# A change to a kernel

A Trainium2 kernel in Tile for eight cores. Each change is traced through the code before it is run; then its result is given, and at the end why.

## The inputs

From the reference program:

~~~python
D_MODEL = 2048
BATCH = 1
SEQ = 512
DEPTH = 1
GRID_W = 64
CTX_LEN = 256
EPS = 1e-6
N_MOD = 6
M_HEADS = 4
M_HEAD_DIM = 256
M_WIDTH = M_HEADS * M_HEAD_DIM
M_CHUNK = 64
M_GATES = 4 * M_HEADS
M_COLS = 4 * M_WIDTH + M_GATES
CV_WIDTH = D_MODEL - M_WIDTH
CV_KSIZE = 31
CV_COLS = 2 * CV_WIDTH
D_MIX = M_WIDTH + CV_WIDTH
N_COLS = M_COLS + CV_COLS
PEER_HEADS = 8
PEER_NKEYS = 128
PEER_EXPERTS = PEER_NKEYS * PEER_NKEYS
PEER_QDIM = 256
PEER_HALF = PEER_QDIM // 2
PEER_TOPK = 16
PEER_BLOCK = 128
kernel_name = 'hybrid_mlstm_conformer_peer_dit'
_drawn_inputs = setup_float32
def setup_float32(seed: int = 0) -> dict:
    key = jax.random.key(0)
    ks = jax.random.split(key, 24)
    D = D_MODEL
    def nrm(k, shape, s):
        return jax.random.normal(k, shape, jnp.float32) * s
    gate_base = jnp.concatenate([jnp.zeros((M_HEADS,), jnp.float32), jnp.linspace(3.0, 6.0, M_HEADS, dtype=jnp.float32),
                                 jnp.zeros((M_HEADS,), jnp.float32), jnp.linspace(3.0, 6.0, M_HEADS, dtype=jnp.float32)])
    return {
        'x': nrm(ks[0], (BATCH, SEQ, D), 1.0),
        'c': nrm(ks[1], (BATCH, D), 1.0),
        'ctx': nrm(ks[2], (BATCH, CTX_LEN, D), 1.0),
        'c_ctx': nrm(ks[3], (D,), 1.0),
        'w_mod': nrm(ks[4], (DEPTH, D, N_MOD * D), 0.5 * D ** -0.5),
        'b_mod': nrm(ks[5], (DEPTH, N_MOD * D), 0.02),
        'g_mix': 1.0 + nrm(ks[6], (DEPTH, D), 0.02),
        'g_ffn': 1.0 + nrm(ks[7], (DEPTH, D), 0.02),
        'w_in': nrm(ks[8], (DEPTH, D, N_COLS), D ** -0.5),
        'b_gate': gate_base + nrm(ks[9], (DEPTH, M_GATES), 0.1),
        'g_mhn': 1.0 + nrm(ks[10], (DEPTH, M_WIDTH), 0.02),
        'conv_w': nrm(ks[11], (DEPTH, CV_KSIZE, CV_WIDTH), CV_KSIZE ** -0.5),
        'conv_b': nrm(ks[12], (DEPTH, CV_WIDTH), 0.02),
        'cn_g': 1.0 + nrm(ks[13], (DEPTH, CV_WIDTH), 0.02),
        'cn_b': nrm(ks[14], (DEPTH, CV_WIDTH), 0.02),
        'w_out': nrm(ks[15], (DEPTH, D_MIX, D), D_MIX ** -0.5),
        'w_query': nrm(ks[16], (DEPTH, D, PEER_HEADS * PEER_QDIM), D ** -0.5),
        'sub_keys': nrm(ks[17], (DEPTH, 2, PEER_NKEYS, PEER_HALF), PEER_HALF ** -0.5),
        'u_emb': nrm(ks[18], (DEPTH, PEER_EXPERTS, D), D ** -0.5),
        'v_emb': nrm(ks[19], (DEPTH, PEER_EXPERTS, D), 1.0),
        'g_final': 1.0 + nrm(ks[20], (D,), 0.02),
    }
def setup_float32(seed=0):
    import zlib
    import numpy as np
    out = dict(_drawn_inputs(seed))
    spreads = {}
    factors = {'g_mix': 3.34,
     'g_mhn': 67.899,
     'conv_b': 4.159,
     'cn_g': 56.284,
     'cn_b': 60.404,
     'g_final': 23.435,
     'g_ffn': 11.752}
    for name, (base, spread) in spreads.items():
        noise = np.random.default_rng([zlib.crc32(name.encode()), seed]).standard_normal(out[name].shape)
        drawn = base * np.exp(spread * noise) if base else spread * noise
        out[name] = __import__('jax').numpy.asarray(drawn.astype(out[name].dtype))
    for name, factor in factors.items():
        out[name] = (out[name] * factor).astype(out[name].dtype)
    return out
def setup_inputs():
    return {k: jnp.asarray(v).astype(jnp.bfloat16) for k, v in setup_float32(0).items()}
~~~

## The kernel

This version passes the check below. Parts that the changes do not touch are left out, as marked.

~~~python
import ml_dtypes
import numpy as np
import concourse.bass as bass
import concourse.tile as tile
from concourse import mybir
from concourse.kernels.custom_comms.mesh import (
    tile_mesh_allgather_device,
    tile_mesh_alltoall_device,
    tile_mesh_einops_device,
)
BF = mybir.dt.bfloat16
F32 = mybir.dt.float32
U32 = mybir.dt.uint32
ACT = mybir.ActivationFunctionType
OP = mybir.AluOpType
GROUPS = [list(range(8))]
EPS = 1e-6
# ... lines 18 to 29 left out
def tables():
# ... lines 31 to 34 left out
    mask = np.zeros((2, 128, 2, 4, 256), np.float32)
    for half in range(2):
        t = half * 256 + np.arange(256)
        for j in range(4):
            ss = s[j][:, None]
# ... lines 40 to 42 left out
def kernel(tc: tile.TileContext, ins: dict, outs: list) -> None:
    nc = tc.nc
    pid = nc.partition_id()
    head = pid // 2
    half = pid % 2
# ... lines 48 to 55 left out
    def ag(o, i, pat, stream=None, **sizes):
        tile_mesh_allgather_device(tc, o, i, pat, sizes=sizes or None, replica_groups=GROUPS, stream=stream)
# ... lines 58 to 60 left out
    with ExitStack() as es:
        cp = es.enter_context(tc.sbuf_pool(name="cp", bufs=1))
        pp = es.enter_context(tc.psum_pool(name="pp", bufs=1))
# ... lines 64 to 68 left out
        def alloc(n, top=False):
# ... lines 70 to 73 left out
            off = h[1] - n if top else h[0]
# ... lines 75 to 89 left out
        def T(shape, dt, name, bufs=1, top=False, off=None):
            n = int(np.prod(shape[1:])) * size_of[dt]
            n = (n + 31) // 32 * 32
            if name not in placed:
                placed[name] = (alloc(n * bufs, top) if off is None else off, n * bufs, off is None)
            return cp.tile(shape, dt, name=name, tag=name, bufs=bufs, offset=placed[name][0])
        def free(*names):
            for x in names:
                off, n, own = placed.pop(x)
                if own:
                    give(off, n)
# ... lines 101 to 107 left out
        def mm(shape=(128, 512), name="mm"):
            return pp.tile(list(shape), F32, name=name, tag="mm", bufs=3)
        def sm(shape=(128, 512), name="sm"):
            return pp.tile(list(shape), F32, name=name, tag="sm", bufs=3)
        def tpb(shape, name="tp"):
            return pp.tile(list(shape), BF, name=name, tag="tp", bufs=2)
        C_GFFN, C_GMHN, C_CB, C_CG, C_CBB, C_BM, C_CW = 0, 2, 4, 5, 6, 7, 15
# ... lines 115 to 119 left out
        def ld256(name, src):
            w = T([128, 16, 256], BF, name)
            return w, nc.sync.dma_start(out=w[:], in_=src)
        def ld128(name, c0):
            w = T([128, 16, 128], BF, name)
            return w, nc.sync.dma_start(out=w[:], in_=w_in[:, :, bass.ds(c0, 128)])
# ... lines 126 to 135 left out
        w_sc1, _ = ld256("wm1", mod_cols(1))
        mhalf = T([128, 8], F32, "mhalf")
# ... lines 138 to 143 left out
        cols = T([128, 46], F32, "cols")
        scol = T([128, 16, 2], F32, "scol")
        SH = T([128, 16, 4], BF, "SH")
        ss = T([128, 6, 2], F32, "ss")
        rt = T([128, 6], F32, "rt")
        xh = T([128, 16, 768], BF, "xh")
        xl = T([128, 16, 768], BF, "xl")
        for nm, n in (("wk", 4096), ("wvg", 4224), ("wq", 8192), ("wca", 4096), ("wcb", 4096), ("wo", 8192)):
            placed[nm] = (alloc(n), n, True)
        xt = T([128, 6, 2048], BF, "xt", top=True)
        def ldx(h):
            hc = slice(h * 1024, h * 1024 + 1024)
            r = [nc.sync.dma_start(out=xt[:, 0:2, hc], in_=ins["ctx"][0][:, hc].rearrange("(a p) c -> p a c", p=128))]
            for a in range(2):
                r.append(nc.sync.dma_start(out=xt[:, 2 + 2 * a : 4 + 2 * a, hc], in_=ins["x"][0][a * 256 : a * 256 + 256, hc].rearrange("(a p) c -> p a c", p=128)))
# ... lines 159 to 162 left out
        nc.gpsimd.memset(mhalf[:], -0.5)
# ... lines 164 to 168 left out
        nc.scalar.activation(sg[:], colsC[:, 0:32], ACT.Sigmoid)
# ... lines 170 to 174 left out
        def mod_own(w, bias, name):
            ps = sm((128, 2, 4), "mod_ps")
            for a in range(2):
                for k in range(16):
                    nc.tensor.matmul(ps[:, a, :], w[:, k, a * 128 : a * 128 + 128], sil[:, :, k], start=(k == 0), stop=(k == 15))
            t = T([128, 2, 2], F32, "modt", bufs=2)
            o = T([128, 2, 2], F32, name)
            nc.vector.tensor_copy(t[:], ps[:, :, 2:4])
            nc.vector.tensor_add(o[:], ps[:, :, 0:2], t[:])
            last[0] = nc.vector.tensor_tensor(o[:], o[:], bias.unsqueeze(2).to_broadcast([128, 2, 2]), op=OP.add)
            return o
        last = [None]
        cps_d = tpb([128, 20], "colsD_ps")
# ... lines 188 to 193 stand in the diff
        def stat(tt, h, eng):
            hc = slice(h * 1024, h * 1024 + 1024)
            if eng == "a":
                junk = T([128, 1024], BF, "junk", top=True)
                nc.scalar.activation(junk[:], xt[:, tt, hc], ACT.Square, accum_out=ss[:, tt, h : h + 1])
            else:
                junkv = T([128, 1024], BF, "junkv", top=True)
                return nc.vector.scalar_tensor_tensor(
                    junkv[:], xt[:, tt, hc], 1.0, xt[:, tt, hc], op0=OP.mult, op1=OP.mult, accum_out=ss[:, tt, h : h + 1]
                )
        for tt in range(6):
            lv = stat(tt, 0, "avaava"[tt]) or (tt and lv)
# ... lines 206 to 208 left out
        gmixb = colsD[:, 0:16].rearrange("p (r a) -> p r a", a=2).unsqueeze(3).to_broadcast([128, 8, 2, 2])
        sc4 = scol[:].rearrange("p (r a) v -> p r a v", a=2)
        nc.vector.tensor_scalar(sc4, scall[:], 1.0, None, op0=OP.add)
        have_sc = nc.vector.tensor_mul(sc4, sc4, gmixb)
        upad = T([128, 8, 94], BF, "upad")
        after(nc.gpsimd.memset(upad[:], 0.0), have_sc)
        after(ldrow(rowsB, 0, 2, ins["g_ffn"][0][bass.ds(pid * 256, 256)], nc.gpsimd), have_sc)
        after(ldrow(rowsB, 2, 2, ins["g_mhn"][0][bass.ds(head * 256, 256)], nc.gpsimd), have_sc)
        after(ldrow(rowsB, 4, 1, ins["conv_b"][0][bass.ds(pid * 128, 128)], nc.gpsimd), have_sc)
        after(ldrow(rowsB, 5, 1, ins["cn_g"][0][bass.ds(pid * 128, 128)], nc.gpsimd), have_sc)
        after(ldrow(rowsB, 6, 1, ins["cn_b"][0][bass.ds(pid * 128, 128)], nc.gpsimd), have_sc)
        for j in range(2, 6):
            after(ldrow(rowsB, 3 + 2 * j, 2, ins["b_mod"][0][bass.ds(pid * 256 + j * 2048, 256)], nc.gpsimd), have_sc)
        after(nc.gpsimd.dma_start(out=rowsB[15:46, :], in_=ins["conv_w"][0][:, bass.ds(pid * 128, 128)]), have_sc)
# ... lines 223 to 225 left out
        GROW = (0, 64, 32, 96)
        for j in range(4):
            after(nc.gpsimd.dma_start(out=bgb[GROW[j] : GROW[j] + 1, :], in_=ins["b_gate"][0:1, bass.ds(head + 4 * j, 1)]), have_sc)
        wgz = T([128, 16, 128], BF, "wgz")
        after(nc.gpsimd.memset(wgz[:], 0.0), have_sc)
        selm = T([64, 2, 128], F32, "selm")
# ... lines 232 to 238 stand in the diff
        nc.sync.dma_start(out=wg[:], in_=w_in[:, :, 4096:4112])
        wvg = T([128, 16, 132], BF, "wvg")
        nc.sync.dma_start(out=wvg[:, :, 0:128], in_=w_in[:, :, bass.ds(pid * 128 + 2048, 128)])
        wq, _ = ld256("wq", w_in[:, :, bass.ds(head * 256, 256)])
        wcb, _ = ld128("wcb", pid * 128 + 5136)
        wca, _ = ld128("wca", pid * 128 + 4112)
        kps = [mm(), mm()]
        xps = {}
        def xpose(k):
            ps = xps[k] = pp.tile([128, 768], BF, name="xps", tag=("tp", "sm")[k % 2], bufs=(2, 3)[k % 2])
            for tt in range(6):
                nc.tensor.transpose(ps[:, tt * 128 : tt * 128 + 128], xt[:, tt, k * 128 : k * 128 + 128], ident[:])
        def xevac(k):
            ps = xps[k]
            for v, sl in ((0, slice(256, 768)), (1, slice(0, 256))):
                nc.scalar.activation(xh[:, k, sl], ps[:, sl], ACT.Copy, scale=scol[:, k, v : v + 1])
            for v, sl in ((0, slice(256, 768)), (1, slice(0, 256))):
                nc.vector.scalar_tensor_tensor(xl[:, k, sl], ps[:, sl], scol[:, k, v : v + 1], xh[:, k, sl], op0=OP.mult, op1=OP.subtract)
        for k in range(4):
            xpose(k)
        for k in range(16):
            xevac(k)
            if k < 12:
                xpose(k + 4)
            for i, xx in enumerate((xh, xl)):
# ... lines 264 to 285 stand in the diff
        def bcast_rows(dst_ps, col):
            nc.tensor.matmul(dst_ps, col.to_broadcast([128, 128]), identf[:], start=True, stop=True)
        for b in range(2):
            rps = sm((128, 3, 128), "rps")
            for j in range(3):
                bcast_rows(rps[:, j, :], rt[:, b * 3 + j : b * 3 + j + 1])
            nc.scalar.copy(Rbc[:, b * 384 : b * 384 + 384], rps[:].rearrange("p a b -> p (a b)"))
# ... lines 293 to 295 left out
        nc.vector.tensor_copy(Ro[:], Rbc[:, bass.ds(256 + half * 256, 256)])
        nc.vector.tensor_scalar(Rq[:], Ro[:], 1.0 / 16, None, op0=OP.mult)
        free("xt", "junk", "junkv", "wm1", "sg", "silf", "scall")
        KT = T([128, 2, 2, 768], BF, "KT")
        QT = T([128, 2, 2, 256], BF, "QT")
        V = T([128, 6, 257], BF, "V")
        after(nc.gpsimd.memset(V[:, :, 256:257], 1.0), have_sc)
        so = T([128, 2, 256], F32, "so")
        acol = T([128, 6, 2], F32, "acol")
        emx = T([128, 2, 2], F32, "emx")
        Mb = T([128, 2, 256], F32, "Mb")
        diag = T([128, 31, 128], BF, "diag")
        mask = T([128, 2, 4, 256], BF, "mask")
        def bias_cols(w, ct, name):
            ps = sm((128, 4), "bps")
            for k in range(16):
                nc.tensor.matmul(ps[:], w[:, k, ct * 128 : ct * 128 + 128], SH[:, k, :], start=(k == 0), stop=(k == 15))
            b = T([128, 2], F32, name)
            tmp = T([128, 2], F32, "btmp", bufs=2)
            nc.vector.tensor_copy(tmp[:], ps[:, 2:4])
            nc.vector.tensor_add(b[:], ps[:, 0:2], tmp[:])
            return b
        def evac_hl(ps, n, R, bias, hi_dst, lo_dst):
            t = T([128, 512], F32, "evt", bufs=3)
            nc.vector.tensor_tensor(t[:, 0:n], ps, R, op=OP.mult)
            nc.scalar.activation(hi_dst, t[:, 0:n], ACT.Identity, bias=bias)
            nc.vector.scalar_tensor_tensor(lo_dst, t[:, 0:n], bias, hi_dst, op0=OP.add, op1=OP.subtract)
        wo, d = ld256("wo", w_in[:, :, bass.ds(head * 256 + 3072, 256)])
        after(d, have_sh)
        w_late = {}
        for j in (2, 4):
            w_late[j], _ = ld256(f"wm{j}", mod_cols(j))
        KTo = T([128, 2, 768], BF, "KTo")
        Vo = T([128, 6, 128], BF, "Vo")
        kb = bias_cols(wk, 0, "kb")
        for v in range(2):
            s0, n = (256, 512) if v == 0 else (0, 256)
            evac_hl(kps[v][:, 0:n], n, Rbc[:, s0 : s0 + n], kb[:, v : v + 1], KTo[:, 0, s0 : s0 + n], KTo[:, 1, s0 : s0 + n])
        kd = dp.tile([8, 128, 2, 768], BF, name="kd", tag="kd")
        ag(kd[:], KTo[:], "R p a t -> S R p a t", "k")
        cps_b = tpb([128, 46], "cols_ps")
        nc.tensor.transpose(cps_b[:], rowsB[:], ident[:46, :46])
        nc.vector.tensor_copy(cols[:], cps_b[:])
        for j in range(31):
            nc.gpsimd.tensor_scalar(diag[:, j, :], ident[:], cols[:, C_CW + j : C_CW + j + 1], None, op0=OP.mult)
        gt = T([128, 6, 128], F32, "gt")
        nc.gpsimd.memset(gt[:], 0.0)
        irow = T([64, 768], F32, "irow")
        frow = T([64, 768], F32, "frow")
        lf = T([64, 768], F32, "lf")
        Bc = T([64, 768], F32, "Bc")
        nc.gpsimd.memset(Bc[:], 0.0)
        Mo = T([64, 256], F32, "Mo")
        exo = T([64, 256], F32, "exo")
        vps = []
        for b in range(2):
            ps = mm((128, 3, 132), "vps")
            vps.append(ps)
            for j in range(3):
                tt = b * 3 + j
                tk = slice(tt * 128, tt * 128 + 128)
                for k in range(16):
                    nc.tensor.matmul(ps[:, j, :], xh[:, k, tk], wvg[:, k, :], start=(k == 0), stop=False)
                for k in range(16):
                    nc.tensor.matmul(ps[:, j, 128:132], xl[:, k, tk], wvg[:, k, 128:132], start=False, stop=(k == 15))
            for j in range(3):
                tt = b * 3 + j
                g4 = gt[:, tt, :].rearrange("p (f d z) -> p d f z", f=2, d=2)[:, :, :, 0]
                nc.vector.tensor_scalar(g4, ps[:, j, 128:132].rearrange("p (d f) -> p d f", d=2), rt[:, tt : tt + 1], None, op0=OP.mult)
        vbc = bias_cols(wvg, 0, "vbc")
        gbc = bias_cols(wgz, 0, "gbc")
        nc.vector.tensor_copy(bgc[:], bgb[:])
        nc.vector.tensor_scalar(gbc[:], gbc[:], bgc[:], None, op0=OP.add)
        vb_ps = sm((128, 2, 128), "vb_ps")
        for v in range(2):
            bcast_rows(vb_ps[:, v, :], vbc[:, v : v + 1])
        vb = T([128, 2, 128], F32, "vb")
        nc.scalar.copy(vb[:], vb_ps[:])
        grs = []
        for b in range(2):
            gr = sm((128, 3, 128), "grow")
# ... lines 377 to 393 stand in the diff
        for r in range(2):
            dkt = nc.sync.dma_start(out=KT[:, :, r, :], in_=kd[bass.ds(head * 2 + r, 1), :, :, :].rearrange("o p a t -> (o p) a t"))
        vd = dp.tile([8, 128, 6, 128], BF, name="vd", tag="vd")
        ag(vd[:], Vo[:], "R p a e -> S R p a e", "k2")
        for r in range(2):
            dv = nc.sync.dma_start(out=V[:, :, r * 128 : r * 128 + 128], in_=vd[bass.ds(head * 2 + r, 1), :, :, :].rearrange("o p a e -> (o p) a e"))
        nc.vector.scalar_tensor_tensor(lf[:], frow[:], 0.0, lf[:], op0=OP.min, op1=OP.subtract)
        def scan(dst, src, o0, o1):
            nc.vector.tensor_tensor_scan(dst[0:1, :], src[0:1, :], src[0:1, :], 0.0, op0=o0, op1=o1)
            a, b = slice(0, 256), slice(256, 768)
            nc.vector.tensor_tensor_scan(
                dst[32:33, a][:, ::-1], src[32:33, a][:, ::-1], src[32:33, a][:, ::-1], 0.0, op0=o0, op1=o1
            )
            nc.vector.tensor_tensor_scan(
# ... lines 408 to 428 stand in the diff
            ps = mm()
            for k in range(16):
                nc.tensor.matmul(ps[:], w[:, k, :], xh[:, k, 256:768], start=(k == 0), stop=(k == 15))
            t = T([128, 512], F32, "evt", bufs=3)
            nc.vector.tensor_tensor(t[:], ps[:], Rbc[:, 256:768], op=OP.mult)
            if nm == "cb1":
                nc.scalar.activation(t[:], t[:], ACT.Sigmoid, bias=cb[:, 0:1])
            tabs.append((t, cb))
        nc.vector.scalar_tensor_tensor(
            upad[:, :, 15:79], tabs[1][0][:].rearrange("p (a b) -> p a b", a=8), tabs[1][1][:, 0:1],
            tabs[0][0][:].rearrange("p (a b) -> p a b", a=8), op0=OP.add, op1=OP.mult,
        )
        acol_ps = sm((128, 6, 2), "acol_ps")
        for tt in range(6):
            nc.tensor.matmul(acol_ps[:, tt, :], irow[:, tt * 128 : tt * 128 + 128], selm[:, :, 0], start=True, stop=True)
        nc.vector.tensor_copy(acol[:], acol_ps[:])
        ecol_ps = sm((128, 2, 2), "ecol_ps")
        for t2 in range(2):
            nc.tensor.matmul(ecol_ps[:, t2, :], exo[:, t2 * 128 : t2 * 128 + 128], selm[:, :, 0], start=True, stop=True)
        Mb_ps = sm((128, 2, 256), "Mb_ps")
        for d in range(2):
            nc.tensor.matmul(Mb_ps[:, d, :], selm[:, d, :], Mo[:], start=True, stop=True)
        nc.vector.tensor_copy(Mb[:], Mb_ps[:])
        cps = mm(name="cps")
# ... lines 453 to 462 stand in the diff
        uT_off = alloc(64 * 1024)
        un_off = alloc(12 * 1024)
        w_late[5], _ = ld256("wm5", mod_cols(5))
        xo = T([128, 4, 256], BF, "xo")
        nc.sync.dma_start(out=xo[:], in_=ins["x"][0][:, bass.ds(pid * 256, 256)].rearrange("(a p) c -> p a c", p=128))
# ... lines 468 to 483 stand in the diff
                    for k in range(8):
                        nc.tensor.transpose(ps[:, k, :], un[:, (kk * 8 + k) * 128 : (kk * 8 + k + 1) * 128], ident[:])
                    if kk == 0:
                        nc.vector.tensor_copy(uT[:, 0:8, :], ps[:])
# ... lines 488 to 493 stand in the diff
            for k in range(16):
                nc.tensor.matmul(ps[:, 0:256], wo[:, k, ct * 128 : ct * 128 + 128], xh[:, k, own], start=(k == 0), stop=(k == 15))
            t = T([128, 512], F32, "evt", bufs=3)
# ... lines 497 to 505 stand in the diff
                    nc.scalar.activation(W[:, d, st, :], Mb[:, d, :], ACT.Exp, scale=-1.0, bias=acol[:, st, d : d + 1])
                else:
                    nc.vector.scalar_tensor_tensor(
                        W[:, d, st, :], Mb[:, d, :], acol[:, st, d : d + 1], mask[:, d, st - 2, :], op0=OP.subtract, op1=OP.max
                    )
                    nc.scalar.activation(W[:, d, st, :], W[:, d, st, :], ACT.Exp, scale=-1.0)
        y = T([128, 2, 512], F32, "y")
        cbias = cols[:, C_CB : C_CB + 1]
        nc.scalar.activation(y[:, 0, :], cps[:], ACT.Identity, bias=cbias)
        nc.scalar.activation(y[:, 1, :], cps[:], ACT.Square, bias=cbias)
        for st in range(6):
            ps = mm()
            i = 0
            for a, b in ((0, 0), (1, 0), (0, 1)):
                for dt in range(2):
                    nc.tensor.matmul(ps[:, 0:256], KT[:, a, dt, st * 128 : st * 128 + 128], QT[:, b, dt, :], start=(i == 0), stop=(i == 5))
                    i += 1
            nc.scalar.copy(Ssb[:, st, :], ps[:, 0:256])
        cst_ps = sm((128, 2, 4), "cst_ps")
# ... lines 525 to 529 left out
        csta = T([128, 8, 8], F32, "csta")
        ag(csta[:], csto[:], "R p f -> S p R f", "c")
        nps = {}
        def numer(d):
            for t2 in range(2):
                ps = nps[d, t2] = mm((128, 257), "nps")
                for st in range(6):
                    nc.tensor.matmul(ps[:], Pb[:, d, st, t2 * 128 : t2 * 128 + 128], V[:, st, :], start=(st == 0), stop=(st == 5))
                nc.scalar.copy(num[d][:, t2, :], ps[:])
        for d in range(2):
            for st in range(6):
# ... lines 541 to 550 stand in the diff
        nc.vector.tensor_tensor(dinv[:], dinv[:], emx[:].rearrange("p t d -> p d t"), op=OP.max)
        nc.vector.reciprocal(dinv[:], dinv[:])
        hss = T([128, 2], F32, "hss")
        hfs = []
        for t2 in range(2):
            hf = T([128, 256], F32, "hf", bufs=2)
            nc.vector.tensor_scalar(hf[:], num[0][:, t2, 0:256], dinv[:, 0, t2 : t2 + 1], None, op0=OP.mult)
            nc.vector.scalar_tensor_tensor(hf[:], num[1][:, t2, 0:256], dinv[:, 1, t2 : t2 + 1], hf[:], op0=OP.mult, op1=OP.add)
            hj = T([128, 256], BF, "hj", bufs=2)
            nc.scalar.activation(hj[:], hf[:], ACT.Square, accum_out=hss[:, t2 : t2 + 1])
# ... lines 561 to 575 stand in the diff
            hn = T([128, 256], BF, "hn", bufs=2)
            nc.vector.tensor_scalar(hn[:], hfs[t2][:], hss[:, t2 : t2 + 1], None, op0=OP.mult)
            for et in range(2):
                nc.tensor.transpose(hT_ps[:, et, t2 * 128 : t2 * 128 + 128], hn[:, et * 128 : et * 128 + 128], ident[:])
        for et in range(2):
# ... lines 581 to 603 stand in the diff
        xd = T([128, 2, 512], BF, "xd")
        for ct in range(2):
            ps = tpb([128, 512], "xo_ps")
            for tt in range(4):
                nc.tensor.transpose(ps[:, tt * 128 : tt * 128 + 128], xo[:, tt, ct * 128 : ct * 128 + 128], ident[:])
            nc.vector.tensor_copy(xd[:, ct, :], ps[:])
        skT = T([128, 2, 128], BF, "skT")
        sk_ps = tpb([128, 2, 128], "sk_ps")
# ... lines 612 to 620 stand in the diff
            ps = mm()
            for kt in range(16):
                if kt < 8:
                    h, et = kt // 2, kt % 2
                    rhs = mall[:, 2 * h : 2 * h + 2, et, :]
                else:
                    rhs = cvall[:, kt - 8, :]
                nc.tensor.matmul(ps[:], wout[:, kt, ct * 128 : ct * 128 + 128], rhs, start=(kt == 0), stop=(kt == 15))
            nc.vector.scalar_tensor_tensor(x1T[:, ct, :], ps[:], m_ga1[:, ct, 0:1], xd[:, ct, :], op0=OP.mult, op1=OP.add)
            sq = T([128, 512], BF, "sq", bufs=2)
            nc.scalar.activation(sq[:], x1T[:, ct, :], ACT.Square)
            if ct == 1:
                fill(1)
            for tt in range(4):
                nc.tensor.matmul(sq2_ps[:, ct, tt : tt + 1], sq[:, tt * 128 : tt * 128 + 128], ones_b[:], start=True, stop=True)
        sqo = T([128, 8], F32, "sqo")
# ... lines 637 to 643 stand in the diff
        nc.gpsimd.tensor_tensor(r2[:], r2[:], mhalf[:, 0:4], op=OP.pow)
        r2_ps = sm((128, 4, 128), "r2_ps")
        for tt in range(4):
            bcast_rows(r2_ps[:, tt, :], r2[:, tt : tt + 1])
        free("y", "csto", "csta", "cst", "crs", "cvT", "xo")
        h2 = T([128, 2, 8, 512], BF, "h2")
        for ct in range(2):
            t = T([128, 512], F32, "h2t", bufs=2)
            h2o = T([128, 512], BF, "h2o", bufs=2)
# ... lines 653 to 659 stand in the diff
        def h2k(j):
            return h2[:, j // 8, j % 8, :]
# ... lines 662 to 672 stand in the diff
        gao = T([16, 256], F32, "gao")
        def x1_exchange():
            for tt in range(4):
                ps = sm((128, 256), "x1ps")
                for ct in range(2):
                    nc.tensor.transpose(ps[:, ct * 128 : ct * 128 + 128], x1T[:, ct, tt * 128 : tt * 128 + 128], identf[:])
                nc.scalar.copy(x1t[:, tt, :], ps[:])
            a2a(x1o[:], x1t[:], "R (S t) a f -> S (R t) a f", "c")
            ga_ps = sm((16, 2, 128), "ga_ps")
            for a in range(2):
                nc.tensor.matmul(ga_ps[:, a, :], m_ga2[:, a, 0:1].to_broadcast([128, 16]), identf[:], start=True, stop=True)
            nc.scalar.copy(gao[:], ga_ps[:].rearrange("p a b -> p (a b)"))
            ag(ga2[:], gao[:], "R t f -> S (R t) f", "c")
        free("wq2", "h2t", "h2o", "sq")
# ... lines 687 to 691 left out
        gsrc = ins["g_final"][:].rearrange("(g f) -> g f", g=8)
        for g in range(8):
            nc.sync.dma_start(out=gfb[g * 16 : g * 16 + 16, :], in_=gsrc[g : g + 1, :].to_broadcast([16, 256]))
        give(un_off, 12 * 1024)
# ... lines 696 to 699 left out
        def scores(tt):
            ps = sm((128, 2, 128), "s_ps")
            for q in range(2):
                nc.tensor.matmul(ps[:, q, :], qT[:, q, tt * 128 : tt * 128 + 128], skT[:, q, :], start=True, stop=True)
            nc.scalar.copy(s4[:, tt, :, :], ps[:])
        def topk(tt):
# ... lines 706 to 713 left out
            nc.vector.tensor_scalar(nm[:], top[:, :, 0], -1.0, None, op0=OP.mult)
            E = T([128, 128], BF, "E", bufs=2)
            nc.scalar.activation(E[:], s[:, 1, :], ACT.Exp, bias=nm[:, 1:2])
            w1 = T([128, 16], F32, "w1", bufs=2)
            nc.scalar.activation(w1[:], top[:, 0, :], ACT.Exp, bias=nm[:, 0:1])
            cand = T([128, 16, 16], F32, "cand", bufs=2)
            t2b = top[:, 1, :].unsqueeze(1).to_broadcast([128, 16, 16])
            nc.vector.tensor_tensor(cand[:], top[:, 0, :].unsqueeze(2).to_broadcast([128, 16, 16]), t2b, op=OP.add)
# ... lines 722 to 744 left out
            nc.vector.tensor_scalar(w1b[:], w1[:], Z[:], None, op0=OP.mult)
            Ew = T([128, 16, 128], BF, "Ew", bufs=2)
            nc.gpsimd.tensor_tensor(
                Ew[:], E[:].unsqueeze(1).to_broadcast([128, 16, 128]), w1b[:].unsqueeze(2).to_broadcast([128, 16, 128]), op=OP.mult
            )
            Q = T([128, 16, 128], BF, "Q", bufs=2)
            nc.vector.tensor_tensor(
                Q[:], s[:, 1, :].unsqueeze(1).to_broadcast([128, 16, 128]), thr[:].unsqueeze(2).to_broadcast([128, 16, 128]), op=OP.is_ge
            )
            nc.vector.tensor_tensor(Q[:], Q[:], Ew[:], op=OP.mult)
            Qr = T([128, 16, 128], BF, "Qr", bufs=2)
            a2a(Qr[:], Q[:], "R (S t) a j -> S (R a) t j", "q")
            st_[tt] = [ixf, Qr]
        def index_exchange(tt):
            scT_ps = sm((16, 128), "scT_ps")
            nc.tensor.transpose(scT_ps[:], st_[tt][0][:], identf[:])
            scT = T([16, 128], BF, "scT", bufs=2)
            nc.scalar.copy(scT[:], scT_ps[:])
            sr = T([128, 16], BF, "sr", bufs=2)
            a2a(sr[:], scT[:].rearrange("p (s t) -> p s t", s=8), "R a S t -> S (R a) t", "q")
            st_[tt].append(sr)
        def onehot(tt):
            P1 = T([128, 16, 128], BF, "P1", bufs=2)
            nc.vector.tensor_tensor(
                P1[:], iota[:].unsqueeze(1).to_broadcast([128, 16, 128]), st_[tt][2][:].unsqueeze(2).to_broadcast([128, 16, 128]), op=OP.is_equal
            )
            st_[tt].append(P1)
        def gates_out(tt):
            _, Qr, _, P1 = st_[tt]
            Gs = T([128, 8, 16, 16], BF, "Gs")
            for g in range(4):
                ps = sm((128, 4, 128), "g_ps")
# ... lines 777 to 782 left out
                else:
                    nc.scalar.copy(dst, src)
            a2a(G[tt][:].rearrange("p r i t -> p r (i t)"), Gs[:].rearrange("p s i t -> p s (i t)"), "R p S f -> S p R f", "g")
        v_e = ins["v_emb"][0].rearrange("(i p) d -> p i d", p=128)
        vts = {}
        def ffn1(i):
            fill(i + 1 - len(uts))
            ps = mm()
# ... lines 791 to 800 stand in the diff
        plan = {
            0: [x1_exchange], 2: [lambda: index_exchange(0)], 3: [lambda: topk(1)], 4: [lambda: onehot(0)],
            5: [lambda: index_exchange(1)], 6: [lambda: gates_out(0), lambda: topk(2), lambda: onehot(1)],
            8: [lambda: index_exchange(2)], 9: [lambda: gates_out(1), lambda: topk(3), lambda: onehot(2)],
# ... lines 805 to 810 left out
        free("qT", "s4", "sw", "cand", "cw", "Q", "Ew", "h2", "x1T", "x1t")
        fin = {}
        def finish(tt):
# ... lines 814 to 819 left out
            nc.vector.scalar_tensor_tensor(fj[:], yf[:], 1.0, yf[:], op0=OP.mult, op1=OP.mult, accum_out=fss[:])
            fps = sm((128, 1), "fps")
            nc.tensor.matmul(fps[:], blk[:], fss[:], start=True, stop=True)
            fr = T([128, 1], F32, "fr", bufs=2)
            nc.vector.tensor_scalar(fr[:], fps[:], 1.0 / 2048, EPS, op0=OP.mult, op1=OP.add)
            nc.gpsimd.tensor_tensor(fr[:], fr[:], mhalf[:, 0:1], op=OP.pow)
            ob = T([128, 256], BF, "obf", bufs=2)
            nc.vector.scalar_tensor_tensor(ob[:], yf[:], fr[:], gfb[:], op0=OP.mult, op1=OP.mult)
            oa = T([128, 2048], BF, "oa", bufs=2)
            ag(oa[:].rearrange("p (g f) -> p g f", g=8), ob[:], "R (g t) f -> S (R t) g f", "o", t=16)
            nc.sync.dma_start(out=out[tt * 128 : tt * 128 + 128, :], in_=oa[:])
        acts = {}
        def make_act(tt, groups):
            if tt not in acts:
                acts[tt] = T([128, 16, 128], BF, "act", bufs=2)
            for g in groups:
                gi = slice(4 * g, 4 * g + 4)
                nc.vector.tensor_tensor(
                    acts[tt][:, gi, :].rearrange("p i (r t) -> p i r t", r=8),
                    gact[:, gi, tt * 128 : tt * 128 + 128].rearrange("p i (r t) -> p i r t", r=8),
                    G[tt][:, :, gi, :].rearrange("p r i t -> p i r t"), op=OP.mult,
# ... lines 841 to 843 left out
        for tt in range(4):
            rs = T([128, 256], BF, "rs", bufs=2)
            for c in range(4):
                po = T([128, 2, 256], BF, "po", bufs=4)
                ps = mm()
# ... lines 849 to 862 left out
~~~

## The check

Each version is built for the chip and then run in the instruction-level simulator with its race detector on. The run must end, and the outputs must be finite and agree with the reference within bounds. A version can fail by a data race, a semaphore race, a deadlock, NaN or inf, wrong values, a read of memory that it has not written, or a refusal by the build. The simulator fills memory that was never written with NaN and refuses most reads of bytes that still belong to an earlier tile. Tile gives a tile its slot at its first write; tiles of one tag take their slots in the order in which the code first writes them, while other ready work may be reordered; a deadlock over slots is found when the kernel is built. The race detector takes semaphore waits and drains, with what follows from them, as order. Queue order serves between TensorE's matmuls and transposes, except in the row-tile case below; on another engine it does not order a compute instruction's write after an earlier compute instruction's read, whatever the distance. It also counts as data races, when nothing orders them, two engines on one PSUM bank and 32-partition quadrant, reads included; two matmuls from different row tiles of one tiling mode into one bank and quadrant; and two Pool instructions in which different Q7 cores both read or both write the same 16 partitions, the cores being counted from each operand's start partition. A wait on an engine's compute instruction covers its earlier compute instructions. Most reads of SBUF or PSUM bytes last written under another tensor's name are refused, padding included.

## Change 1, to the kernel above

~~~diff
--- before.py
+++ after.py
@@ -188,6 +188,7 @@
         nc.tensor.transpose(cps_d[:], rowsD[:], ident[:20, :20])
         nc.vector.tensor_copy(colsD[:], cps_d[:])
         m_sc1 = mod_own(w_sc1, colsD[:, 18:20], "m_sc1")
+        wk, d = ld128("wk", pid * 128 + 1024)
         xh1 = ldx(1)
         scall = T([128, 8, 2, 2], F32, "scall")
         ag(scall[:], m_sc1[:], "R p c v -> S p R c v", "a")
@@ -232,7 +233,6 @@
         after(nc.gpsimd.memset(selm[:], 0.0), have_sc)
         for d in range(2):
             after(nc.gpsimd.memset(selm[32 * d : 32 * d + 1, d, :], 1.0), have_sc)
-        wk, d = ld128("wk", pid * 128 + 1024)
         placed["wm0"] = (alloc(8192, True), 8192, True)
         w_sh1, _ = ld256("wm0", mod_cols(0))
         wg = T([128, 16, 16], BF, "wg")
@@ -264,22 +264,19 @@
                 for v in range(2):
                     s0, n = (256, 512) if v == 0 else (0, 256)
                     nc.tensor.matmul(kps[v][:, 0:n], wk[:, k, :], xx[:, k, s0 : s0 + n], start=(k == 0 and i == 0), stop=(k == 15 and i == 1))
+            if 4 <= k < 10:
+                stat(k - 4, 1, "av"[k % 2])
             if k == 3:
                 m_sh1 = mod_own(w_sh1, colsD[:, 16:18], "m_sh1")
                 shall = T([128, 8, 2, 2], F32, "shall")
                 ag(shall[:], m_sh1[:], "R p c v -> S p R c v", "a")
-        if True:
-            for tt in range(6):
-                stat(tt, 1, "av"[tt % 2])
-            if True:
-                nc.vector.tensor_add(rt[:], ss[:, :, 0], ss[:, :, 1])
-                nc.vector.tensor_scalar(rt[:], rt[:], 1.0 / 2048, EPS, op0=OP.mult, op1=OP.add)
-                nc.gpsimd.tensor_tensor(rt[:], rt[:], mhalf[:, 0:6], op=OP.pow)
-            if True:
-                wg4 = wg[:].rearrange("p k (j h) -> p k j h", h=4)[:, :, :, bass.ds(head, 1)]
-                nc.vector.tensor_copy(wvg[:, :, 128:132].unsqueeze(3), wg4)
-                for j in range(4):
-                    nc.gpsimd.tensor_copy(wgz[:, :, GROW[j] : GROW[j] + 1], wvg[:, :, 128 + j : 129 + j])
+        nc.vector.tensor_add(rt[:], ss[:, :, 0], ss[:, :, 1])
+        nc.vector.tensor_scalar(rt[:], rt[:], 1.0 / 2048, EPS, op0=OP.mult, op1=OP.add)
+        nc.gpsimd.tensor_tensor(rt[:], rt[:], mhalf[:, 0:6], op=OP.pow)
+        wg4 = wg[:].rearrange("p k (j h) -> p k j h", h=4)[:, :, :, bass.ds(head, 1)]
+        nc.vector.tensor_copy(wvg[:, :, 128:132].unsqueeze(3), wg4)
+        for j in range(4):
+            nc.gpsimd.tensor_copy(wgz[:, :, GROW[j] : GROW[j] + 1], wvg[:, :, 128 + j : 129 + j])
         Rbc = T([128, 768], F32, "Rbc")
         Ro = T([128, 256], F32, "Ro")
         Rq = T([128, 256], F32, "Rq")
@@ -377,17 +374,33 @@
             for j in range(3):
                 nc.tensor.transpose(gr[:, j, :], gt[:, b * 3 + j, :], identf[:])
             grs.append(gr[:].rearrange("p a b -> p (a b)"))
+        own = bass.ds(256 + half * 256, 256)
+        qst = []
+        def qproj(ct):
+            qb = bias_cols(wq, ct, f"qb{ct}")
+            nc.vector.tensor_scalar(qb[:], qb[:], 1.0 / 16, None, op0=OP.mult)
+            ps = mm()
+            for i in range(32):
+                k, xx = i // 2, (xh, xl)[i % 2]
+                nc.tensor.matmul(ps[:, 0:256], wq[:, k, ct * 128 : ct * 128 + 128], xx[:, k, own], start=(i == 0), stop=(i == 31))
+            qst.append((ps, qb))
+        def qevac(ct):
+            ps, qb = qst[ct]
+            evac_hl(ps[:, 0:256], 256, Rq[:], qb[:, 0:1], QT[:, 0, ct, :], QT[:, 1, ct, :])
         segs = ((0, 0, 256, 1), (0, 256, 384, 0), (1, 0, 384, 0))
         for b, c0, c1, v in segs:
             nc.scalar.activation(frow[:, b * 384 + c0 : b * 384 + c1], grs[b][64:128, c0:c1], ACT.Identity, bias=gbc[64:128, v : v + 1])
         nc.scalar.activation(lf[:], frow[:], ACT.Abs)
         nc.scalar.activation(lf[:], lf[:], ACT.Exp, scale=-1.0)
-        nc.scalar.activation(lf[:], lf[:], ACT.Ln, bias=1.0)
         for b, c0, c1, v in segs:
             nc.vector.tensor_scalar(irow[:, b * 384 + c0 : b * 384 + c1], grs[b][0:64, c0:c1], gbc[0:64, v : v + 1], None, op0=OP.add)
+        qproj(0)
         for tt in range(6):
             v = 1 if tt < 2 else 0
             vin = nc.vector.scalar_tensor_tensor(Vo[:, tt, :], vps[tt // 3][:, tt % 3, 0:128], rt[:, tt : tt + 1], vb[:, v, :], op0=OP.mult, op1=OP.add)
+        qevac(0)
+        nc.scalar.activation(lf[:], lf[:], ACT.Ln, bias=1.0)
+        qproj(1)
         w_late[3], d = ld256("wm3", mod_cols(3))
         after(d, vin)
         nc.sync.dma_start(out=mask[:], in_=t_mask[bass.ds(half, 1), :, :].rearrange("o p (d j t) -> (o p) d j t", d=2, j=4))
@@ -408,21 +421,11 @@
                 dst[32:33, b][:, ::-1], src[32:33, b][:, ::-1], src[32:33, b][:, ::-1], dst[32:33, 0:1], op0=o0, op1=o1
             )
         scan(Bc, lf, OP.add, OP.bypass)
-        own = bass.ds(256 + half * 256, 256)
-        qev = []
-        for ct in range(2):
-            qb = bias_cols(wq, ct, f"qb{ct}")
-            nc.vector.tensor_scalar(qb[:], qb[:], 1.0 / 16, None, op0=OP.mult)
-            ps = mm()
-            for i in range(32):
-                k, xx = i // 2, (xh, xl)[i % 2]
-                nc.tensor.matmul(ps[:, 0:256], wq[:, k, ct * 128 : ct * 128 + 128], xx[:, k, own], start=(i == 0), stop=(i == 31))
-            if ct == 0:
-                nc.vector.tensor_sub(irow[:], irow[:], Bc[:])
-                scan(frow, irow, OP.max, OP.max)
-                nc.vector.tensor_copy(Mo[:], frow[:, bass.ds(256 + half * 256, 256)])
-                nc.vector.tensor_add(exo[:], Mo[:], Bc[:, bass.ds(256 + half * 256, 256)])
-            evac_hl(ps[:, 0:256], 256, Rq[:], qb[:, 0:1], QT[:, 0, ct, :], QT[:, 1, ct, :])
+        qevac(1)
+        nc.vector.tensor_sub(irow[:], irow[:], Bc[:])
+        scan(frow, irow, OP.max, OP.max)
+        nc.vector.tensor_copy(Mo[:], frow[:, bass.ds(256 + half * 256, 256)])
+        nc.vector.tensor_add(exo[:], Mo[:], Bc[:, bass.ds(256 + half * 256, 256)])
         tabs = []
         for w, nm in ((wcb, "cb1"), (wca, "cb0")):
             cb = bias_cols(w, 0, nm)
@@ -453,10 +456,6 @@
         for j in range(31):
             nc.tensor.matmul(cps[:].rearrange("p (a b) -> p a b", a=8), diag[:, j, :], upad[:, :, j : j + 64], start=(j == 0), stop=(j == 30))
         nc.scalar.activation(emx[:], ecol_ps[:], ACT.Exp, scale=-1.0)
-        m_ga1 = mod_own(w_late[2], cols[:, C_BM : C_BM + 2], "m_ga1")
-        m_sc2 = mod_own(w_late[4], cols[:, C_BM + 4 : C_BM + 6], "m_sc2")
-        m_sh2 = mod_own(w_late[3], cols[:, C_BM + 2 : C_BM + 4], "m_sh2")
-        free("wm2", "wm3", "wm4")
         free("wm0", "m_sh1", "wk", "wvg", "wg", "wgz", "KTo", "Vo", "gt", "frow", "lf", "Bc", "vb")
         free("irow", "Mo", "exo", "selm", "Rq", "Rbc", "xl", "wq", "wca", "wcb")
         give(placed["xh"][0], placed["xh"][1])
@@ -468,16 +467,21 @@
         skn = T([128, 2, 128], BF, "skn")
         nc.sync.dma_start(out=skn[:], in_=ins["sub_keys"][0].rearrange("q n d -> n q d"))
         wout, _ = ld256("wout", ins["w_out"][0].rearrange("(k p) c -> p k c", p=128))
-        wq2, _ = ld256("wq2", ins["w_query"][0].rearrange("(k p) c -> p k c", p=128))
         u_e = ins["u_emb"][0]
         uts = []
+        uns = []
+        def fetch():
+            i = len(uns)
+            if i < 16:
+                un = T([128, 2048], BF, "un", bufs=3, off=un_off)
+                nc.sync.dma_start(out=un[:], in_=u_e[i * 128 : i * 128 + 128, :])
+                uns.append(un)
         def fill(n):
             for _ in range(n):
                 i = len(uts)
                 if i == 16:
                     return
-                un = T([128, 2048], BF, "un", bufs=3, off=un_off)
-                nc.sync.dma_start(out=un[:], in_=u_e[i * 128 : i * 128 + 128, :])
+                un = uns[i]
                 uT = T([128, 16, 128], BF, f"uT{i}", off=uT_off + i * 4096)
                 for kk in range(2):
                     ps = tpb([128, 8, 128])
@@ -488,6 +492,9 @@
                     else:
                         nc.scalar.copy(uT[:, 8:16, :], ps[:])
                 uts.append(uT)
+                fetch()
+        for _ in range(3):
+            fetch()
         def oproj(ct):
             ob = bias_cols(wo, ct, f"ob{ct}")
             ps = mm()
@@ -497,9 +504,9 @@
             nc.vector.tensor_tensor(t[:, 0:256], ps[:, 0:256], Ro[:], op=OP.mult)
             nc.scalar.activation(so[:, ct, :], t[:, 0:256], ACT.Sigmoid, bias=ob[:, 0:1])
         num = [T([128, 2, 257], F32, f"num{d}") for d in range(2)]
-        W = T([128, 2, 6, 256], F32, "W")
-        Ssb = T([128, 6, 256], F32, "Ssb")
-        Pb = T([128, 2, 6, 256], BF, "Pb")
+        W = T([128, 2, 6, 256], F32, "W", off=uT_off + 48 * 1024)
+        Ssb = T([128, 6, 256], F32, "Ssb", off=uT_off + 42 * 1024)
+        Pb = T([128, 2, 6, 256], BF, "Pb", off=uT_off + 36 * 1024)
         for st in (2, 0, 1, 3, 4, 5):
             for d in range(2):
                 if st < 2:
@@ -541,10 +548,34 @@
                 nc.vector.tensor_mul(Pb[:, d, st, :], Ssb[:, st, :], W[:, d, st, :])
         oproj(0)
         numer(0)
+        cst = T([128, 8], F32, "cst")
+        nc.vector.tensor_reduce(cst[:], csta[:].rearrange("p r f -> p f r"), axis=mybir.AxisListType.X, op=OP.add)
+        nc.vector.tensor_scalar(cst[:], cst[:], 1.0 / 1024, None, op0=OP.mult)
+        cmu = cst[:, 0:4]
+        crs = T([128, 4], F32, "crs")
+        nc.vector.tensor_mul(crs[:], cmu, cmu)
+        nc.vector.tensor_sub(crs[:], cst[:, 4:8], crs[:])
+        nc.vector.tensor_scalar(crs[:], crs[:], 0.0, EPS, op0=OP.max, op1=OP.add)
+        nc.gpsimd.tensor_tensor(crs[:], crs[:], mhalf[:, 0:4], op=OP.pow)
         oproj(1)
+        cb_ps = [sm((128, 4, 128), "cb_ps") for _ in range(2)]
+        for tt in range(4):
+            bcast_rows(cb_ps[0][:, tt, :], cst[:, tt : tt + 1])
+        for tt in range(4):
+            bcast_rows(cb_ps[1][:, tt, :], crs[:, tt : tt + 1])
         numer(1)
+        nc.vector.tensor_tensor(y[:, 0, :], y[:, 0, :], cb_ps[0][:].rearrange("p a b -> p (a b)"), op=OP.subtract)
+        nc.vector.tensor_tensor(y[:, 0, :], y[:, 0, :], cb_ps[1][:].rearrange("p a b -> p (a b)"), op=OP.mult)
+        nc.scalar.activation(y[:, 1, :], y[:, 0, :], ACT.Sigmoid, scale=cols[:, C_CG : C_CG + 1], bias=cols[:, C_CBB : C_CBB + 1])
+        nc.vector.tensor_scalar(y[:, 0, :], y[:, 0, :], cols[:, C_CG : C_CG + 1], cols[:, C_CBB : C_CBB + 1], op0=OP.mult, op1=OP.add)
+        cvT = T([128, 512], BF, "cvT")
+        nc.vector.tensor_mul(cvT[:], y[:, 0, :], y[:, 1, :])
         placed.pop("xh")
         free("wo", "Ro", "evt")
+        free("W", "Ssb", "Pb", "KT", "QT", "mask", "diag", "Mb", "upad")
+        mall = T([128, 8, 2, 256], BF, "mall")
+        cvall = T([128, 8, 512], BF, "cvall")
+        ag(cvall[:], cvT[:], "R p t -> S p R t", "c")
         dinv = T([128, 2, 2], F32, "dinv")
         for d in range(2):
             nc.scalar.activation(dinv[:, d, :], num[d][:, :, 256], ACT.Abs)
@@ -561,15 +592,12 @@
             hfs.append(hf)
         nc.vector.tensor_scalar(hss[:], hss[:], 1.0 / 256, EPS, op0=OP.mult, op1=OP.add)
         nc.gpsimd.tensor_tensor(hss[:], hss[:], mhalf[:, 0:2], op=OP.pow)
-        cst = T([128, 8], F32, "cst")
-        nc.vector.tensor_reduce(cst[:], csta[:].rearrange("p r f -> p f r"), axis=mybir.AxisListType.X, op=OP.add)
-        nc.vector.tensor_scalar(cst[:], cst[:], 1.0 / 1024, None, op0=OP.mult)
-        cmu = cst[:, 0:4]
-        crs = T([128, 4], F32, "crs")
-        nc.vector.tensor_mul(crs[:], cmu, cmu)
-        nc.vector.tensor_sub(crs[:], cst[:, 4:8], crs[:])
-        nc.vector.tensor_scalar(crs[:], crs[:], 0.0, EPS, op0=OP.max, op1=OP.add)
-        nc.gpsimd.tensor_tensor(crs[:], crs[:], mhalf[:, 0:4], op=OP.pow)
+        fill(2)
+        m_ga1 = mod_own(w_late[2], cols[:, C_BM : C_BM + 2], "m_ga1")
+        m_sc2 = mod_own(w_late[4], cols[:, C_BM + 4 : C_BM + 6], "m_sc2")
+        m_sh2 = mod_own(w_late[3], cols[:, C_BM + 2 : C_BM + 4], "m_sh2")
+        m_ga2 = mod_own(w_late[5], cols[:, C_BM + 6 : C_BM + 8], "m_ga2")
+        free("wm2", "wm3", "wm4")
         hT_ps = tpb([128, 2, 256], "hT_ps")
         mT = T([128, 2, 256], BF, "mT")
         for t2 in range(2):
@@ -581,23 +609,8 @@
             nc.vector.scalar_tensor_tensor(
                 mT[:, et, :], hT_ps[:, et, :], cols[:, C_GMHN + et : C_GMHN + et + 1], so[:, et, :], op0=OP.mult, op1=OP.mult
             )
-        free("W", "Ssb", "Pb", "KT", "QT", "mask")
-        mall = T([128, 8, 2, 256], BF, "mall")
-        cvall = T([128, 8, 512], BF, "cvall")
         ag(mall[:], mT[:], "R p e t -> S p R e t", "m")
-        cb_ps = [sm((128, 4, 128), "cb_ps") for _ in range(2)]
-        for tt in range(4):
-            bcast_rows(cb_ps[0][:, tt, :], cst[:, tt : tt + 1])
-        for tt in range(4):
-            bcast_rows(cb_ps[1][:, tt, :], crs[:, tt : tt + 1])
-        nc.vector.tensor_tensor(y[:, 0, :], y[:, 0, :], cb_ps[0][:].rearrange("p a b -> p (a b)"), op=OP.subtract)
-        nc.vector.tensor_tensor(y[:, 0, :], y[:, 0, :], cb_ps[1][:].rearrange("p a b -> p (a b)"), op=OP.mult)
-        nc.scalar.activation(y[:, 1, :], y[:, 0, :], ACT.Sigmoid, scale=cols[:, C_CG : C_CG + 1], bias=cols[:, C_CBB : C_CBB + 1])
-        nc.vector.tensor_scalar(y[:, 0, :], y[:, 0, :], cols[:, C_CG : C_CG + 1], cols[:, C_CBB : C_CBB + 1], op0=OP.mult, op1=OP.add)
-        cvT = T([128, 512], BF, "cvT")
-        nc.vector.tensor_mul(cvT[:], y[:, 0, :], y[:, 1, :])
-        ag(cvall[:], cvT[:], "R p t -> S p R t", "c")
-        m_ga2 = mod_own(w_late[5], cols[:, C_BM + 6 : C_BM + 8], "m_ga2")
+        wq2, _ = ld256("wq2", ins["w_query"][0].rearrange("(k p) c -> p k c", p=128))
         gs2 = T([128, 2], F32, "gs2")
         nc.vector.scalar_tensor_tensor(gs2[:], m_sc2[:, :, 0], 1.0, cols[:, C_GFFN : C_GFFN + 2], op0=OP.add, op1=OP.mult)
         free("wm5")
@@ -612,9 +625,9 @@
         for q in range(2):
             nc.tensor.transpose(sk_ps[:, q, :], skn[:, q, :], ident[:])
         nc.vector.tensor_copy(skT[:], sk_ps[:])
-        fill(3)
+        fill(4)
         free("num0", "num1", "dinv", "hss", "hf", "hj", "hn", "mT")
-        free("V", "so", "upad", "Mb", "diag")
+        free("V", "so")
         x1T = T([128, 2, 512], F32, "x1T")
         sq2_ps = sm((128, 2, 4), "sq2_ps")
         for ct in range(2):
@@ -637,7 +650,7 @@
         nc.vector.tensor_copy(sqo[:], sq2_ps[:].rearrange("p a b -> p (a b)"))
         sqa = T([128, 16, 4], F32, "sqa")
         ag(sqa[:].rearrange("p (r c) t -> p r (c t)", r=8), sqo[:], "R p f -> S p R f", "h")
-        fill(2)
+        fill(3)
         r2 = T([128, 4], F32, "r2")
         nc.vector.tensor_reduce(r2[:], sqa[:].rearrange("p r t -> p t r"), axis=mybir.AxisListType.X, op=OP.add)
         nc.vector.tensor_scalar(r2[:], r2[:], 1.0 / 2048, EPS, op0=OP.mult, op1=OP.add)
@@ -653,7 +666,7 @@
             nc.vector.tensor_tensor(t[:], x1T[:, ct, :], r2_ps[:].rearrange("p a b -> p (a b)"), op=OP.mult)
             nc.scalar.activation(h2o[:], t[:], ACT.Identity, scale=gs2[:, ct : ct + 1], bias=m_sh2[:, ct, 0:1])
             ag(h2[:, ct, :, :], h2o[:], "R p t -> S p R t", f"h{ct}")
-        fill(5)
+        fill(16)
         free("xd", "wout", "mall", "cvall")
         gact = T([128, 16, 512], BF, "gact")
         G = [T([128, 8, 16, 16], BF, f"G{tt}") for tt in range(4)]
@@ -662,11 +675,13 @@
         def kof(j):
             return (j % 8) * 2 + j // 8
         qT = T([128, 2, 512], BF, "qT")
+        qps = [mm(name="qps"), mm(name="qps")]
+        for hf_ in range(2):
+            for q in (1, 0):
+                for j in range(hf_ * 8, hf_ * 8 + 8):
+                    nc.tensor.matmul(qps[q][:], wq2[:, kof(j), q * 128 : q * 128 + 128], h2k(j), start=(j == 0), stop=(j == 15))
         for q in (1, 0):
-            ps = mm(name="qps")
-            for j in range(16):
-                nc.tensor.matmul(ps[:], wq2[:, kof(j), q * 128 : q * 128 + 128], h2k(j), start=(j == 0), stop=(j == 15))
-            nc.scalar.copy(qT[:, q, :], ps[:])
+            nc.scalar.copy(qT[:, q, :], qps[q][:])
         ga2 = T([128, 256], F32, "ga2")
         x1o = T([128, 4, 256], F32, "x1o")
         x1t = T([128, 4, 256], F32, "x1t")
@@ -791,10 +806,12 @@
             for j in range(16):
                 nc.tensor.matmul(ps[:], uts[i][:, kof(j), :], h2k(j), start=(j == 0), stop=(j == 15))
             nc.scalar.activation(gact[:, i, :], ps[:], ACT.Gelu)
-            if i % 2:
-                v2 = T([128, 2, 2048], BF, f"v{i - 1}", off=uT_off + (i - 1) * 4096)
-                nc.sync.dma_start(out=v2[:], in_=v_e[:, i - 1 : i + 1, :])
-                vts[i - 1], vts[i] = v2[:, 0, :], v2[:, 1, :]
+            if len(uns) == 16 and i % 2:
+                while len(vts) <= i:
+                    a = len(vts)
+                    v2 = T([128, 2, 2048], BF, f"v{a}", off=uT_off + a * 4096)
+                    nc.sync.dma_start(out=v2[:], in_=v_e[:, a : a + 2, :])
+                    vts[a], vts[a + 1] = v2[:, 0, :], v2[:, 1, :]
         for tt in range(4):
             scores(tt)
         topk(0)
~~~

### Trace

1. Hunks in order.
 - 188/232: `wk` load moves ahead of `ldx(1)`; name `d` rebound; preplaced bytes of `wk`.
 - 264: `stat(k - 4, 1, ...)` moves into the k loop (`xt`, `ss`, `junk`, `junkv`); the rest is dedented.
 - 377/408: Q projection split into `qproj`/`qevac`, moved earlier (`mm`, `sm`, `evt`, `QT`); `Ln` on `lf` issued later.
 - 453: three `mod_own` calls and the free of `wm2`..`wm4` move later.
 - 468/488: `un` loads split off as `fetch`; `wq2` load moves later.
 - 497: `W`, `Ssb`, `Pb` get offsets inside the `uT` area.
 - 541/561/581: conv norm (`cst`, `crs`, `cb_ps`, `cvT`) and its gather move earlier; `mall`, `cvall` allocated earlier; `fill(2)` and the `mod_own` calls inserted.
 - 612/637/653: fill counts and frees.
 - 662: `qps` becomes two open banks.
 - 791: condition on the `v2` loads.

2. `wk` early. `placed["wk"]` is set by the preplacing loop, before this hunk, so `T` finds its offset; nothing owned those bytes since. `d` becomes a DMA instruction, then `for d in range(2)` leaves it 1. The printed next user is `wo, d = ld256(...)`, which sets its own. Lines 223 to 225 are left out, and the verdict does not rest on them. The later `placed["wm0"] = (alloc(8192, True), ...)` takes new bytes from the top either way.

3. `stat` in the loop. k=4 gives tt=0 with "a", k=5 gives tt=1 with "v", k=9 gives tt=5 with "v". All six columns `ss[:, 0..5, 1]` are written, by the same engine as in the removed loop, where tt%2 chose. The inputs `xt[:, tt, 1024:2048]` come from `xh1 = ldx(1)`, emitted before. `nc.vector.tensor_add(rt[:], ss[:, :, 0], ss[:, :, 1])` follows the whole loop. Closed.

4. `mm` slots (3) around `qproj`. First writes in order: kps0, kps1, vps0, vps1, q0, q1, cb1, cb0, cps. vps0 takes the third slot; vps1 and q0 need the two kps slots, emptied by `evac_hl` on kb, which is emitted earlier. q1 needs vps0 or another slot free. Could q1 wait on readers issued behind it? The readers of `vps` are the g4 multiplies and `vin = nc.vector.scalar_tensor_tensor(Vo...)`; both loops precede `qproj(1)`. `qevac(0)` also precedes `qproj(1)`, and `qevac(1)` precedes the tabs loop. No cycle.

5. `sm` slots (3) there. `grs` holds two banks; `bias_cols(wq, 0, ...)` takes one more. `vb_ps` was emptied by `nc.scalar.copy(vb[:], vb_ps[:])`. Readers of `grs` (the `frow` activations and `irow` adds) stand before `qproj(0)`, so the second bias bank also gets a slot. `evt` has 3 buffers: q0, q1, then two tabs tiles live together; each q tile ends in its own `qevac`. Fine.

6. `lf`: Abs, Exp, then `qevac(0)`, then `Ln`, then `nc.vector.scalar_tensor_tensor(lf[:], frow[:], 0.0, lf[:], ...)`. The reader is still behind the writer. `own` and `Rq` are both set before `qproj(0)`. `exo` and `Mo` follow `scan(frow, irow, ...)`, which follows `scan(Bc, lf, ...)`; the order of values is unchanged.

7. Offsets of `W`, `Ssb`, `Pb`. `W` is 2*6*256*4 = 12288 bytes at 48K to 60K; `Ssb` 6144 at 42K to 48K; `Pb` 2*6*256*2 = 6144 at 36K to 42K. They touch end to end without overlap. `uT{i}` is 4096 bytes at 4096*i, so i=0..8 end at 36K and i=9..14 meet them. Fills after the last read of these three: 2, then 4, 1, 3, so uT9 is written by the `fill(3)` after `sqa`, far behind `numer(1)`, the last reader of `Pb`. A uT tile is written in both halves before `ffn1` reads it, so no old bytes are read under its name.

8. Does that area still hold `xh`, which `oproj` reads after `W` is written? If it did, `W` would wait on a read emitted behind it. The preplaced run is xh 24576, xl 24576, wk 4096, wvg 4224, wq 8192, wca 4096, wcb 4096: 73856 bytes, all given back before `uT_off = alloc(64 * 1024)`, and 65536 fits in it. With `off = ... h[0]`, `uT_off` is then xh's start and xh spans 0 to 24K, below 36K. The hole search itself is in left-out lines. `xl`, `wk`, `wvg` and `wq` under 24K to 64K have their last reads in emitted code above. `uT0` lands on xh, but its fill comes after both `oproj` calls.

9. Space. `wm2`, `wm3`, `wm4` live longer (24576), while W+Ssb+Pb stop taking their own 24576 and `wq2` (8192) is allocated later. The live total is no larger in the middle section. Contiguous pieces: `un_off` needs 12288, and gt, irow, frow, lf, Bc freed are five times 3072. `mall` needs 8192 and `wo` returns 8192; `cvall` needs 8192, and Mb+diag+mask returns 2048+7936+4096. The exact layout cannot be formed because `alloc` is left out, so fragmentation remains a small open risk.

10. `fetch`. Three DMAs first (un0..2, bufs=3). `fill` for i transposes `uns[i]`, then fetches i+3, whose slot is that of un i, released by transposes already emitted. Middle: i=8 fetches 11. Last: i=12 fetches 15; i=13..15 find `i < 16` false. `uns[i]` always exists when `fill` reads it. `fill(16)` stops at 16, so every `un` is consumed before `give(un_off, 12 * 1024)`. The sync queue may hold `wq2` behind an un load, but the transposes it waits for do not need `wq2`.

11. Conv norm earlier. `csta` is written by its gather before `cst` reads it. `y` is evacuated before; `cst_ps` work stands above, so the Sigmoid overwrite of `y[:, 1, :]` is a later write whose order Tile tracks. `cb_ps` holds two `sm` banks across `numer(1)`, which uses only `mm`; the next `sm` users come after the y operations. Each 128-column matmul in a `cb_ps` bank is start and stop at once, and nothing accumulates, so the Trainium skill's PSUM page, by which such a start clears bits and not data, leaves the neighbours intact. The pow goes to Pool on SBUF operands `crs` and `mhalf`; legal.

12. Gathers. On stream "c" the order stays csta, cvall, then the `x1_exchange` calls; "m" now follows cvall. Every core runs the same order. `mall` and `cvall` may sit on KT, diag, mask, Mb, wo; the readers of all of these are emitted above, so readiness cannot wait on later work.

13. Frees. `upad`, `Mb`, `diag` left the later list, so there is no second pop. `evt` and `Ro` have no later use. `wm2`..`wm4` go after their three `mod_own` reads, and `wm5` after `m_ga2`. `own` False for W, Ssb, Pb keeps `uT_off` from being handed out.

14. `mod_own` block: `sm` tiles one at a time, `modt` bufs=2, each read at once. `m_sc2` and `cols` exist before `gs2`. `hT_ps` takes a `tp` slot after the four fill tiles, each emptied by its copy. Fine.

15. `qps`: two `mm` tiles in separate banks, first write to `qps[1]`, then `qps[0]`. Interleaved groups in one bank would lose sums by the skill's `first_mm` rule; two tiles have two banks. start at j=0, stop at j=15 for both; the copies follow. `wq2` is loaded before and freed after.

16. `v2`: `len(uns) == 16` holds from `fill(16)`. i=1 gives a=0, i=3 a=2, i=15 a=14: 8192 bytes at a*4096 over uT a and a+1, both already used by `ffn1`. All sixteen `vts` exist at the end.

17. Weighing. No fault met. The riskiest new access is the write of `W`, `Ssb`, `Pb` inside the `uT` area; it is closed by the 36K offset above xh's 24K and by uT9 coming only in the third later fill. The residue is allocator fragmentation. The forecast is that the version passes.

Verdict before the run: it passes the check (chance of passing: 82 in 100).

### Result

The version passed the check.

## Why change 1 passed

A near version deadlocked:

~~~text
concourse.bass_interp.DeadlockException: Deadlock detected!
Tile cand_2139 (needed by I-2140, InstTensorTensor from kernel.py::735) is waiting for a slot of tag 'cand' (without tag= or offset=, a tile's tag is its name) of pool 'cp' (bufs=2); live tiles on the bytes of that tag's free slots: un_2001.
Tile x1ps_2206 (needed by I-2207, InstMatmult from kernel.py::692) is waiting for a slot of tag 'sm' of pool 'pp' (bufs=3); all of that tag's slots are held by x1ps_2194, x1ps_2198, x1ps_2202.
If the tiles on a line above must be live at the same time, raise bufs= for their tag or give some of them another tag.
[cut]
~~~

From that version to this one:

~~~diff
--- before.py
+++ after.py
@@ -593,4 +593,5 @@
         nc.vector.tensor_scalar(hss[:], hss[:], 1.0 / 256, EPS, op0=OP.mult, op1=OP.add)
         nc.gpsimd.tensor_tensor(hss[:], hss[:], mhalf[:, 0:2], op=OP.pow)
+        fill(2)
         m_ga1 = mod_own(w_late[2], cols[:, C_BM : C_BM + 2], "m_ga1")
         m_sc2 = mod_own(w_late[4], cols[:, C_BM + 4 : C_BM + 6], "m_sc2")
@@ -625,5 +626,5 @@
             nc.tensor.transpose(sk_ps[:, q, :], skn[:, q, :], ident[:])
         nc.vector.tensor_copy(skT[:], sk_ps[:])
-        fill(3)
+        fill(4)
         free("num0", "num1", "dinv", "hss", "hf", "hj", "hn", "mT")
         free("V", "so")
@@ -650,5 +651,5 @@
         sqa = T([128, 16, 4], F32, "sqa")
         ag(sqa[:].rearrange("p (r c) t -> p r (c t)", r=8), sqo[:], "R p f -> S p R f", "h")
-        fill(2)
+        fill(3)
         r2 = T([128, 4], F32, "r2")
         nc.vector.tensor_reduce(r2[:], sqa[:].rearrange("p r t -> p t r"), axis=mybir.AxisListType.X, op=OP.add)
@@ -666,5 +667,5 @@
             nc.scalar.activation(h2o[:], t[:], ACT.Identity, scale=gs2[:, ct : ct + 1], bias=m_sh2[:, ct, 0:1])
             ag(h2[:, ct, :, :], h2o[:], "R p t -> S p R t", f"h{ct}")
-        fill(5)
+        fill(16)
         free("xd", "wout", "mall", "cvall")
         gact = T([128, 16, 512], BF, "gact")
~~~

The easiest place to break is the reuse of the three `un` buffers. `fetch` runs three tiles ahead of `fill`, and `give(un_off, 12 * 1024)` then returns their bytes to other names. `fill(16)` keeps this right. The earlier calls fill 2, 4, 1 and 3 tiles, 10 in all; `fill(16)` does the remaining six and returns at `if i == 16`. Every `un` then has its last transposes emitted before the bytes can go to `cand`.

The near version filled 3, 1, 2 and 5, 11 tiles, while 3 + 11 = 14 had been fetched. Tiles 11, 12 and 13 were still unread at `give`. Their readers came only from `fill(i + 1 - len(uts))` in `ffn1`, first at i = 11, behind `topk(0)`. The message fits: `cand_2139` waits for a slot whose bytes hold the live `un_2001`.

The `x1ps` line is likely a consequence; the message is cut, and the full cycle is not shown. With the three other counts raised but `fill(5)` kept, the total would be 15, leaving one `un` unread (not run).

The deciding rule, from the message and the code, is that a tile cannot take bytes whose live owner is released only by work that cannot proceed past the waiter. The build finds this deadlock, so nothing would reach a chip.

The trace in hindsight. Step 10 decided it: "every `un` is consumed before `give(un_off, 12 * 1024)`". That is exactly what the near version lacked. Step 17 ranked `W`, `Ssb` and `Pb` in the `uT` area as the riskiest access, while the near run failed over `un`.

One detail is false: step 17 puts uT9 in the third later fill. The later fills run 2, 4, 1, 3, so uT9 is written in the fourth, the `fill(3)` that step 7 names; the conclusion there still holds. The other counts were recomputed: 73856 preplaced bytes, 24576 for `W`, `Ssb` and `Pb`, and uT9 inside `fill(3)`.

Steps 8, 9 and 12 rested partly on the left-out body of `alloc` and on guessed placements. The pass settles the doubt about space and fragmentation for this build.

To carry over. When loads are prefetched ahead of their consumer in a kernel that hands the buffers' bytes to other tiles by hand, count the tiles fetched and consumed at the point of hand-back, and check that every fetched tile has its last reader emitted before it.
